# A change to a kernel

A Trainium2 kernel in raw Bass. Each change is traced through the code before it is run; then its result is given, and at the end why.

## The inputs

From the reference program:

~~~python
D_MODEL = 1024
BATCH = 1
SEQ = 512
DEPTH = 2
DEC_BATCH = 8
DEC_SEQ = 1
PAST_LEN = 256
PAGE_SIZE = 128
N_SUB = 3
POOL_WINDOWS = (2, 4, 8, 16)
POOL_GROUPS = 4
POOL_GROUP_DIM = D_MODEL // 16
POOL_WIDTH = POOL_GROUPS * POOL_GROUP_DIM
POOL_STATE = max(POOL_WINDOWS) - 1
HGRN_HEADS = 4
HGRN_K = 128
HGRN_V = D_MODEL // 16
HGRN_F_WIDTH = HGRN_HEADS * HGRN_K
HGRN_I_WIDTH = HGRN_HEADS * HGRN_V
HGRN_CHUNK = 64
F_FLOOR = 1e-30
N_HEADS = 8
N_KV_HEADS = 2
HEAD_DIM = 64
GROUP = N_HEADS // N_KV_HEADS
ATTN_WIDTH = N_HEADS * HEAD_DIM
KV_WIDTH = N_KV_HEADS * HEAD_DIM
IDX_HEADS = 4
IDX_DIM = 64
TOPK_MAX = 256
Q_BLOCK = 128
ROPE_THETA = 10000.0
ATTN_SCALE = HEAD_DIM ** -0.5
IDX_SCALE = (IDX_DIM * IDX_HEADS) ** -0.5
NEG_BIG = -1e30
N_BRANCH = 3
D_FF = 2816
EPS = 1e-6
IN_WIDTH = sum(IN_SPLITS)
kernel_name = 'hybrid_pool_hgrn2_dsa_macaron_step'
~~~

The reference program's inputs, by name, type and shape:

~~~text
x_prompt: float32 [1, 512, 1024]
x_sample: float32 [8, 1, 1024]
c_prompt: float32 [1, 1024]
c_sample: float32 [8, 1024]
cache_k: float32 [2, 20, 128, 2, 64]
cache_v: float32 [2, 20, 128, 2, 64]
cache_ki: float32 [2, 20, 128, 64]
page_table: int32 [8, 2]
state_pool: float32 [2, 8, 15, 256]
state_hgrn: float32 [2, 8, 4, 128, 64]
ada_w: float32 [2, 1024, 9216]
ada_b: float32 [2, 9216]
norm_g: float32 [2, 3, 1024]
ffn_wg: float32 [2, 2, 1024, 2816]
ffn_wu: float32 [2, 2, 1024, 2816]
ffn_wd: float32 [2, 2, 2816, 1024]
w_in: float32 [2, 1024, 5956]
pool_w: float32 [2, 4, 64, 64]
pool_scale: float32 [2, 256]
hgrn_lb: float32 [2, 512]
hgrn_onorm: float32 [2, 64]
q_norm: float32 [2, 64]
k_norm: float32 [2, 64]
w_ba: float32 [2, 256, 1024]
w_bb: float32 [2, 256, 1024]
w_bc: float32 [2, 512, 1024]
w_out: float32 [2, 1024, 1024]
~~~

## The kernel

This version passes the check below. Parts that the changes do not touch are left out, as marked.

~~~python
import numpy as np
import concourse.bass as bass
from concourse import mybir
from contextlib import ExitStack
F32 = mybir.dt.float32
F32R = mybir.dt.float32r
U32 = mybir.dt.uint32
I32 = mybir.dt.int32
ACT = mybir.ActivationFunctionType
ALU = mybir.AluOpType
AX = mybir.AxisListType
P = 128
DEPTH = 2
D_MODEL = 1024
KT = D_MODEL // P
SEQ = 512
NB = 8
COLS = SEQ + NB
HALF = COLS // 2
TT = SEQ // P
# ... lines 21 to 23 left out
N_SUB = 3
# ... lines 25 to 41 left out
EPS = 1e-6
F_FLOOR = 1e-30
PRIMED = 1
SLOT = 2048
ROT = 15
CC = 1 + NB
# ... lines 48 to 60 left out
LAYER_SLOTS = _at
USED = {name: used for name, _, used in SEGMENTS}
SLOTS = {name: n for name, n, _ in SEGMENTS}
ADA_CHUNKS = 4
ADA_N = 384
ADA_SLOTS = 2 * KT
ADA_Q = ADA_N // P
ADA_NORM = 4
# ... lines 69 to 75 left out
LAYER_MAIN = _at
# ... lines 77 to 180 left out
def build(nc, d):
    ctx = ExitStack()
    with ctx:
        cursor = [16512]
        def sb(name, shape, dt=F32, at=None):
            size = 4 * int(np.prod(shape[1:]))
            if at is None:
                at = cursor[0]
# ... lines 189 to 198 left out
        ada_w = [sb(f"ada_w{j}", [P, ADA_CHUNKS, ADA_N]) for j in range(2)]
# ... lines 200 to 204 left out
        cond = sb("cond", [P, KT, CC])
        ident = sb("ident", [P, P])
# ... lines 207 to 220 left out
        def area(name, shape, at, dt=F32):
            return sb(name, shape, dt, base + at)
        mid_hi = area("mid_hi", [P, UP[0], COLS], 0, F32R)
# ... lines 224 to 229 stand in the diff
        diag = area("diag", [P, COLS], 33024)
        norm_ms = area("norm_ms", [P, 4, TT + 1], 35104)
        rstd = area("rstd", [P, COLS], 39264)
# ... lines 233 to 318 left out
        gate_e = sb("gate_e", [P, EARLY_GATES, COLS], at=x_at)
        part = area("part", [P, 3, HALF], 79040)
        bank = [ctx.enter_context(nc.psum_tensor(f"bank{b}", [P, 512], F32)) for b in range(8)]
        ada_bank = bank[7]
        def sem(name):
            return ctx.enter_context(nc.semaphore(name))
        const_loaded = sem("const_loaded")
        x_loaded = sem("x_loaded")
        x_stored = sem("x_stored")
        x_restored = sem("x_restored")
        w_loaded = [sem(f"w_loaded{j}") for j in range(2)]
# ... lines 330 to 335 stand in the diff
        ada_turned = sem("ada_turned")
        ada_taken = sem("ada_taken")
        main_full = sem("main_full")
        main_taken = [sem(f"main_taken{b}") for b in range(4)]
# ... lines 340 to 345 stand in the diff
        diag_ready = sem("diag_ready")
        squared = sem("squared")
        root_ready = sem("root_ready")
# ... lines 349 to 396 left out
        def main_unit(l, stage, n=0):
# ... lines 398 to 403 left out
        def wait_side(eng, *key):
            n, b, _ = side_unit(*key)
            eng.wait_ge(side_full, n + 1)
            return bank[4 + b], side_taken[b]
        def wait_side_taken(eng, *key):
            n, b, use = side_unit(*key)
            eng.wait_ge(side_taken[b], use + 1)
        def main_use(l, stage, r=0):
            return (LAYER_MAIN * l + MAIN0[stage]) // 4 + r
        def slot_use(l, stage, r=0):
# ... lines 414 to 430 left out
        def newton_rsqrt(chain_, mean, rt, tmp, out):
            v = nc.vector
            chain_.link(v.reciprocal(rt, rt))
            chain_.link(v.tensor_tensor(tmp, rt, rt, ALU.mult))
            chain_.link(v.scalar_tensor_tensor(out=tmp, in0=tmp, scalar=-0.5, in1=mean, op0=ALU.mult, op1=ALU.mult))
            chain_.link(v.scalar_tensor_tensor(out=out, in0=tmp, scalar=1.5, in1=rt, op0=ALU.add, op1=ALU.mult))
        def rotate(eng, chain_, t, a, b):
            hw = HD // 2
            chain_.link(eng.tensor_tensor(a[:], rot[:, t], rot_ms[:, 3, t, :].unsqueeze(2).to_broadcast([P, ROT, HD]),
                                          ALU.mult))
            eng.tensor_tensor(b[:, :, 0:hw], a[:, :, hw:HD],
                              rope[:, t, 1, 0:hw].unsqueeze(1).to_broadcast([P, ROT, hw]), ALU.mult)
            eng.tensor_tensor(b[:, :, hw:HD], a[:, :, 0:hw],
                              rope[:, t, 1, hw:HD].unsqueeze(1).to_broadcast([P, ROT, hw]), ALU.mult)
            chain_.link(eng.tensor_tensor(rot[:, t], a[:], rope[:, t, 0, :].unsqueeze(1).to_broadcast([P, ROT, HD]),
                                          ALU.mult))
            return eng.tensor_tensor(rot[:, t], rot[:, t], b[:], ALU.add)
# ... lines 448 to 456 stand in the diff
                               ("gather_heads", gather_heads), ("page_table", page_ids),
                               ("ada_select", ada_select)):
                src = d[name]
                if name == "spread_idx":
# ... lines 461 to 469 stand in the diff
            def load_w(l, stage, r, j):
                use = slot_use(l, stage, r)
                sp.wait_ge(w_split[j], use + PRIMED)
                n = USED[stage]
# ... lines 474 to 483 stand in the diff
                for n, page in enumerate(pages):
                    sp.dma_start(dst[:, n // PAGES, n % PAGES, :],
                                 src[l, bass.ds(page, 1)].rearrange("o p n -> p (o n)")).then_inc(loaded, 16)
            def load_adas(sub, first, end):
                if sub < DEPTH * N_SUB:
                    with sp.Fori(first // 2, end // 2) as r:
                        for j in range(2):
                            load_ada(sub, r, j)
            for l in range(DEPTH):
                mix, after = N_SUB * l + 2, N_SUB * l + 3
                for stage, slots, _ in SEGMENTS:
                    early = 0
# ... lines 496 to 502 stand in the diff
                        load_adas(mix, 0, ADA_NORM)
                    elif stage == "up10":
                        load_adas(after, ADA_SLOTS - ADA_NORM, ADA_SLOTS)
                    elif stage == "merge":
                        load_adas(mix, KT, ADA_SLOTS)
                        load_adas(after, 0, KT + 2)
                        sp.wait_ge(index_used, INDEX_USES * (l + 1))
                        load_pages(l, ki_page, d["cache_ki"], ki_loaded)
                        load_adas(after, KT + 2, ADA_SLOTS - ADA_NORM)
                        sp.wait_ge(rotT_copied, l + 1)
                        sp.wait_ge(side_full, SIDE[(l, "logits", TT - 1, NH - 1)] + 1)
# ... lines 514 to 529 left out
            sp.wait_ge(x_updated, x_updates(DEPTH * N_SUB))
            for k in range(2):
                sp.dma_start(d["y"][:, 4 * k:4 * k + 4, :], x[:, 4 * k:4 * k + 4, :]).then_inc(stored, 16)
            sp.wait_ge(stored, 16 * (2 + DEPTH * STORES))
        @block.gpsimd
        def _(pool):
            for semaphore in primed:
                pool.sem_inc(semaphore, PRIMED)
            pool.memset(ones[:], 1.0).then_inc(setup_done, 1)
            pool.memset(h_hi[:, :, COLS:].bitcast(F32), 0.0).then_inc(setup_done, 1)
            pool.memset(h_lo[:, :, COLS:].bitcast(F32), 0.0).then_inc(setup_done, 1)
# ... lines 541 to 545 left out
            def square(sub, k):
                before = SQUARES * sub + 2 * k - 1
                if sub == 0:
                    if k == 0:
                        pool.wait_ge(x_loaded, 32)
# ... lines 551 to 554 left out
                else:
# ... lines 556 to 558 left out
                    pool.tensor_tensor(sq_sum[:], sq_sum[:], sq[:], ALU.add).then_inc(squared, 1)
            steps = Chain(pool, pool_step)
# ... lines 561 to 565 left out
            def rotary(l):
                pool.wait_ge(rot_scale_ready, l + 1)
                pool.wait_ge(rot_scaled, 5 * (l + 1))
                for t in range(ROT_DVE, TT + 1):
                    rotate(pool, steps, t, rot_c, rot_d).then_inc(rotated_pool, 1)
# ... lines 571 to 573 left out
            for l in range(DEPTH):
                for stage, slots, _ in SEGMENTS:
# ... lines 576 to 583 left out
                    if sub == N_SUB * l or sub == N_SUB * DEPTH:
                        with pool.Fori(0, slots // 2) as r:
# ... lines 586 to 594 left out
                                square(sub, k)
        @block.scalar
        def _(act):
# ... lines 598 to 604 stand in the diff
            def head(l, stage, r, j, filled):
                act.wait_ge(w_loaded[j], 16 * (slot_use(l, stage, r) + 1))
                if filled is not None:
                    act.wait_ge(main_full, filled)
                n = USED[stage]
                s.copy(w_hi[j][:, 0:n], raw[j][:, 0:n]).then_inc(head_split[j], 1)
            stages = [(l, name, n) for l in range(DEPTH) for name, n, _ in SEGMENTS]
            def head_after(l, stage, slot):
                filled = LAYER_MAIN * l + MAIN0[stage] + slot_end(stage, slot)
                at = [i for i, (l_, name, _) in enumerate(stages) if (l_, name) == (l, stage)][0]
                ahead = slot + 2
                if ahead >= stages[at][2]:
# ... lines 617 to 620 left out
            def down(l, stage):
                first = LAYER_MAIN * l + MAIN0[stage]
# ... lines 623 to 628 left out
            def ffn_up(l, stage, tiles):
                first = LAYER_MAIN * l + MAIN0[stage]
                def turn(r, last):
                    for j in range(2):
                        for hf in range(2):
                            use = main_use(l, stage, 2 * r + j)
                            wait_main(act, main_unit(l, stage, 8 * r + 4 * j + 2 * hf))
                            act.wait_ge(main_taken[2 * hf + 1], use + PRIMED)
                            s.activation(silu_g[:, hf, :], bank[2 * hf][:, 0:HALF], ACT.Silu)\
                             .then_inc(main_taken[2 * hf], 1)
                            act.wait_ge(main_taken[2 * hf + 1], use + 1 + PRIMED)
# ... lines 640 to 643 left out
                        else:
                            head(l, stage, r + 1, j, first + 4 * (2 * r + j + 1))
                with act.Fori(0, tiles // 2 - 1) as r:
                    turn(r, False)
                turn(tiles // 2 - 1, True)
            def norm(sub):
                l, j3 = divmod(sub, N_SUB)
                md = mod[sub % N_SUB]
# ... lines 652 to 657 stand in the diff
                act.wait_ge(scaled_ready, 9 * sub + 1)
                s.copy(h_hi[:, :, SEQ:COLS], h_s[:]).then_inc(h_hi_ready, 1)
                for k in range(KT):
# ... lines 661 to 663 left out
                if j3 == 1:
# ... lines 665 to 709 left out
            def last_token_unit(eng, l, n=23):
                unit = main_unit(l, "token", n)
                eng.wait_ge(main_taken[unit % 4], unit // 4 + 1 + PRIMED)
# ... lines 713 to 729 left out
            def rotary(l):
# ... lines 731 to 737 left out
                s.activation(rot_ms[:, 1], rot_ms[:, 0], ACT.Sqrt).then_inc(root_ready, 1)
# ... lines 739 to 757 left out
                        tile = 2 * slot + g // 2 + (EARLY_GATES // 2 if stage == "gates1" else 0)
# ... lines 759 to 761 left out
            def hgrn(l):
# ... lines 763 to 795 left out
                s.activation(o_ms[:, 1], o_ms[:, 0], ACT.Sqrt).then_inc(root_ready, 1)
# ... lines 797 to 843 left out
            def merge(l):
                def gates(unit0, tile0, slots, next_head):
                    for slot in range(slots):
                        for g in range(4):
                            wait_main(act, main_unit(l, "merge", unit0 + 4 * slot + g))
                            s.activation(gate_s[:, tile0 + 2 * slot + g // 2, half(g % 2)], bank[g][:, 0:HALF],
                                         ACT.Sigmoid).then_inc(main_taken[g], 1)
                        next_head(slot)
                def merged(r):
                    for n in range(2):
                        for hf in range(2):
                            act.wait_ge(mrg_ready, 16 * l + 4 * r + 2 * n + hf + 1 + PRIMED)
                            s.copy(mrg_hi[:, bass.ds(2 * r + n, 1), half(hf)].rearrange("p o n -> p (o n)"),
                                   part[:, 2, :]).then_inc(mrg_hi_ready, 1)
                act.wait_ge(mrg_ready, 16 * l + PRIMED)
# ... lines 859 to 864 left out
                first = LAYER_MAIN * l + MAIN0["merge"]
                def turn(r, last):
                    def next_head(slot):
                        if last:
                            head_after(l, "merge", 4 * (r - 1) + slot)
                        else:
                            ahead = slot + 2
                            head(l, "merge", 2 * (r - 1) + ahead // 2, ahead % 2,
                                 first + 24 * r + 8 + (4, 8, 12, 24)[slot] - 24)
                    act.wait_ge(mrg_ready, 16 * l + 4 * r + PRIMED)
                    gates(24 * r - 16, 0, 3, next_head)
                    merged(r)
                    next_head(3)
                with act.Fori(2, 3) as r:
# ... lines 879 to 886 stand in the diff
                    ffn_up(l, f"up0{p_}", UP[p_])
                    down(l, f"down0{p_}")
                norm(N_SUB * l + 1)
# ... lines 890 to 904 left out
                norm(N_SUB * l + 2)
# ... lines 906 to 909 left out
        def _(dve):
            v = nc.vector
            steps = Chain(dve, vector_step)
# ... lines 913 to 919 stand in the diff
            dve.wait_ge(lb_exp, 2)
            link(v.tensor_tensor(lb_tmp[:, 2], lb_tmp[:, 0], lb_tmp[:, 1], ALU.add))
            link(v.reciprocal(lb_tmp[:, 3], lb_tmp[:, 2]))
            link(v.tensor_tensor(lb_tmp[:, 0], lb_tmp[:, 0], lb_tmp[:, 3], ALU.mult))
            link(v.tensor_tensor(lb_tmp[:, 1], lb_tmp[:, 1], lb_tmp[:, 3], ALU.mult))
            link(v.tensor_tensor(lb_tmp[:, 1], lb_tmp[:, 0], lb_tmp[:, 1], ALU.add))
            link(v.tensor_tensor(lb[:, 0], lb_tmp[:, 0], lb_tmp[:, 0], ALU.subtract))
            link(v.tensor_tensor(lb[:, 1], lb_tmp[:, 1], lb_tmp[:, 0], ALU.subtract))
            link(v.tensor_scalar(lb_rest[:], lb[:], -1.0, 1.0, ALU.mult, ALU.add))
            def ada_rows(sub, hh):
                dve.wait_ge(ada_used[1], (ADA_SLOTS * sub + KT * (hh + 1)) // 2 + PRIMED)
                v.tensor_copy(ada_row[:], ada_bank[:, 0:ADA_N]).then_inc(ada_row_ready, 1)
            def ada_take(sub, hh):
                dve.wait_ge(ada_turned, 2 * sub + hh + 1)
                src = ada_bank[:, ADA_N:ADA_N + ADA_Q * ADA_CHUNKS * CC]
                tiles = "p (a h q) -> p h q a"
                v.tensor_tensor(mod[sub % N_SUB][:].rearrange("p (a h q) c -> p h q a c", h=2, q=ADA_Q)[:, hh],
                                src.rearrange("p (q a c) -> p q a c", q=ADA_Q, a=ADA_CHUNKS),
                                bc(ada_b[:, sub, :].rearrange(tiles, h=2, q=ADA_Q)[:, hh].unsqueeze(3),
                                   [P, ADA_Q, ADA_CHUNKS, CC]), ALU.add).then_inc(ada_taken, 1)
            def norm(sub):
                l, j3 = divmod(sub, N_SUB)
                md = mod[sub % N_SUB]
                dve.wait_ge(ada_taken, 2 * (sub + 1))
                link(v.scalar_tensor_tensor(out=md[:, 8:16, :], in0=md[:, 8:16, :], scalar=1.0,
                                            in1=bc(norm_g[:, sub, :].unsqueeze(2), [P, KT, CC]),
# ... lines 946 to 967 stand in the diff
                for k in range(KT + 1):
                    if k < KT:
                        v.scalar_tensor_tensor(out=scaled[:, k, :], in0=x[:, k, 0:SEQ], scalar=md[:, 8 + k, 0:1],
                                               in1=rstd[:, 0:SEQ], op0=ALU.mult, op1=ALU.mult)\
# ... lines 972 to 976 left out
                                        ALU.subtract).then_inc(h_lo_ready, 1)
                    else:
                        dve.wait_ge(h_hi_ready, 9 * sub + 1 + k)
# ... lines 980 to 985 stand in the diff
                        for hf in range(2):
                            use = main_use(l, stage, 2 * r + j)
                            n = count0 + 4 * r + 2 * j + hf
                            wait_main(dve, main_unit(l, stage, 8 * r + 4 * j + 2 * hf + 1))
                            dve.wait_ge(main_taken[2 * hf], use + 1 + PRIMED)
                            v.tensor_tensor(prod[:, hf, :], silu_g[:, hf, :], bank[2 * hf + 1][:, 0:HALF],
                                            ALU.mult).then_inc(main_taken[2 * hf + 1], 1)
                            dve.wait_ge(main_taken[2 * hf + 1], use + 1 + PRIMED)
                            dve.wait_ge(mid_hi_ready, n + 1)
                            at = bass.ds(2 * r + j, 1)
                            v.tensor_tensor(mid_lo[:, at, half(hf)].rearrange("p o n -> p (o n)"), prod[:, hf, :],
                                            mid_hi[:, at, half(hf)].rearrange("p o n -> p (o n)").bitcast(F32),
                                            ALU.subtract).then_inc(mid_lo_ready, 1)
            def residual(l, stage, sub, per_slot, slots):
# ... lines 1000 to 1003 left out
                with dve.Fori(0, slots // 2) as r:
                    steps.loop(r, links, slots // 2)
                    for n in range(tiles):
                        at = r * tiles + n
                        for hf in range(2):
# ... lines 1009 to 1018 left out
                            v.scalar_tensor_tensor(out=xs, in0=bank[b][:, 0:cols.stop - cols.start],
                                                   scalar=md[:, bass.ds(at + 16, 1), 0:1].rearrange("p o c -> p (o c)"),
                                                   in1=xs, op0=ALU.mult, op1=ALU.add).then_inc(main_taken[b], 1)
                        xs = x[:, bass.ds(at, 1), SEQ:COLS].rearrange("p o n -> p (o n)")
                        v.tensor_tensor(xs, xs, x_tmp[:], ALU.add).then_inc(x_updated, 1)
                        dve.wait_ge(x_updated, x0 + at + 1)
                    steps.end()
            def rotary(l):
                unit = main_unit(l, "token", 23)
                dve.wait_ge(main_taken[unit % 4], unit // 4 + 1 + PRIMED)
# ... lines 1029 to 1036 left out
                v.tensor_scalar(rot_ms[:, 0], rot_ms[:, 0], 1.0 / HD, EPS, ALU.mult, ALU.add).then_inc(ms_ready, 1)
                dve.wait_ge(root_ready, 5 * l + 3)
# ... lines 1039 to 1042 left out
                for t in range(ROT_DVE):
                    dve.wait_ge(rot_scaled, 5 * l + t + 1)
                    rotate(v, steps, t, rot_a, rot_b).then_inc(rotated, 1)
# ... lines 1046 to 1055 left out
            def hgrn(l):
# ... lines 1057 to 1063 left out
                def start(hd):
                    dve.wait_ge(main_taken[1], main_use(l, "hgrn", hd) + 1 + PRIMED)
                    dve.wait_ge(main_taken[3], main_use(l, "hgrn", hd) + 1 + PRIMED)
                    link(v.tensor_scalar(hf[:], hf[:], lb_rest[:, l, hd:hd + 1], lb[:, l, hd:hd + 1], ALU.mult, ALU.add))
                    v.tensor_scalar(hk[:], hf[:], -1.0, 1.0, ALU.mult, ALU.add).then_inc(pair_ready, 1)
# ... lines 1069 to 1155 left out
                v.tensor_scalar(o_ms[:, 0], o_ms[:, 0], 1.0 / HV, EPS, ALU.mult, ALU.add).then_inc(ms_ready, 1)
                dve.wait_ge(ms_ready, 2 * l + 2)
                dve.wait_ge(root_ready, 5 * l + 4)
# ... lines 1159 to 1174 left out
            def prompt_index(l, t):
                nk = (t + 1) * P
                for h in range(IDXH):
                    wait_side_taken(dve, l, "index", t, h)
                    v.scalar_tensor_tensor(out=score[:, 0:nk], in0=rel[h % 2][:, 0:nk], scalar=wi[:, t, h:h + 1],
                                           in1=causal[:, SEQ - nk:SEQ] if h == 0 else score[:, 0:nk],
                                           op0=ALU.mult, op1=ALU.add).then_inc(index_used, 1)
# ... lines 1182 to 1193 left out
            def prompt_attention(l, t):
# ... lines 1195 to 1224 left out
                sub, hh = N_SUB * l + 2 + t // 2, t % 2
# ... lines 1226 to 1283 left out
            def merge(l):
                def turn(r, gate):
                    group = projections_at(r)
                    for n in range(2):
                        for hf in range(2):
                            for b in range(3):
                                g = 6 * n + 3 * hf + b
                                wait_main(dve, main_unit(l, "merge", 4 * group + g))
                                if b == 0:
                                    dve.wait_ge(main_taken[3], main_use(l, "merge", group) + PRIMED)
# ... lines 1294 to 1296 left out
                                dve.wait_ge(main_taken[g % 4], main_use(l, "merge", group + g // 4) + 1 + PRIMED)
                            link(v.tensor_tensor(part[:, 0, :], part[:, 0, :], part[:, 1, :], ALU.add))
                            v.tensor_tensor(part[:, 2, :], part[:, 0, :], part[:, 2, :], ALU.add).then_inc(mrg_ready, 1)
                            dve.wait_ge(mrg_ready, 16 * l + 4 * r + 2 * n + hf + 1 + PRIMED)
                            dve.wait_ge(mrg_hi_ready, 16 * l + 4 * r + 2 * n + hf + 1)
                            at = bass.ds(2 * r + n, 1)
                            v.tensor_tensor(mrg_lo[:, at, half(hf)].rearrange("p o n -> p (o n)"), part[:, 2, :],
                                            mrg_hi[:, at, half(hf)].rearrange("p o n -> p (o n)").bitcast(F32),
                                            ALU.subtract).then_inc(mrg_lo_ready, 1)
                for r in range(2):
                    turn(r, lambda tile: (gate_e[:, 6 * r + tile] if 6 * r + tile < EARLY_GATES else gate_s[:, tile]))
                with dve.Fori(2, 4) as r:
                    steps.loop(r - 2, 4, 2)
# ... lines 1310 to 1319 stand in the diff
                    sub = N_SUB * l + 2 * f
                    norm(sub)
                    if f == 1 and sub + 1 < DEPTH * N_SUB:
                        ada_rows(sub + 1, 1)
                    for p_ in range(2):
# ... lines 1325 to 1328 left out
                        if f == 1 and p_ == 0 and sub + 1 < DEPTH * N_SUB:
# ... lines 1330 to 1350 left out
        def _(pe):
            mm = nc.tensor.matmul
            order = [0]
            def open_side(*key):
                n, b, use = side_unit(*key)
                assert n == order[0], (key, n, order[0])
                order[0] += 1
                if use > 0:
                    pe.wait_ge(side_taken[b], use)
                return bank[4 + b]
            def product(out, blocks, ws, xs):
                (wh, wl), (xh, xl) = ws, xs
                for n, (wb, xb) in enumerate(blocks):
                    mm(out, wh(wb), xh(xb), start=(n == 0), stop=False)
                    mm(out, wl(wb), xh(xb), start=False, stop=False)
                    last = mm(out, wh(wb), xl(xb), start=False, stop=(n == len(blocks) - 1))
# ... lines 1367 to 1373 left out
            def wait_slot(l, stage, r, j):
                pe.wait_ge(w_split[j], slot_use(l, stage, r) + 1 + PRIMED)
            def take_main(b, use):
# ... lines 1377 to 1389 stand in the diff
                pe.wait_ge(ada_row_ready, 2 * sub + hh + 1)
                for q in range(ADA_Q):
                    at = ADA_N + q * ADA_CHUNKS * CC
                    last = mm(ada_bank[:, at:at + ADA_CHUNKS * CC], ada_row[:, q * P:(q + 1) * P],
# ... lines 1394 to 1404 stand in the diff
                    cols = slice(t * P, (t + 1) * P) if t < TT else slice(COLS - P, COLS)
                    last = mm(out[:, t:t + 1], sq_sum[:, cols], ones[:, 0:1], start=True, stop=True)
                last.then_inc(side_full, 1)
                outs = [open_side(l, "norm", j3, n) for n in (1, 2)]
                pe.wait_ge(diag_ready, sub + 1)
# ... lines 1410 to 1417 stand in the diff
                for out, (wh, wl), (xh, xl) in zip(outs, w, xs):
                    mm(out, wh, xh, start=(k == 0), stop=False)
                    mm(out, wl, xh, start=False, stop=False)
                    last = mm(out, wh, xl, start=False, stop=(k == KT - 1))
# ... lines 1422 to 1438 left out
            def up_slot(l, stage, r, j):
                wait_slot(l, stage, r, j)
                use = main_use(l, stage, 2 * r + j)
# ... lines 1442 to 1464 left out
            def token_major(l):
# ... lines 1466 to 1474 left out
                for slot in range(7):
                    wait_slot(l, "token", slot // 2, slot % 2)
                    if slot == 0:
                        for u in range(3):
                            take_main(u, main_use(l, "token"))
                        for k in range(KT):
                            wait_h(N_SUB * l + 1, k)
# ... lines 1482 to 1507 left out
            def token_tile_wait(l, n):
                unit = main_unit(l, "token", n)
                pe.wait_ge(main_taken[unit % 4], unit // 4 + 1 + PRIMED)
# ... lines 1511 to 1565 left out
            def hgrn(l):
# ... lines 1567 to 1579 left out
                for hd in range(HH):
                    for n, h in enumerate(LEVELS):
# ... lines 1582 to 1593 left out
                        if hd == HH - 1 and 3 <= n < 3 + KT - ADA_NORM:
                            ada(N_SUB * l + 2, ADA_NORM + n - 3)
# ... lines 1596 to 1598 left out
                    for c in range(TT):
                        cs = slice(c * P, (c + 1) * P)
                        last = nc.tensor.transpose(out[:, cs], km[fin][:, cs], ident[:])
                    last.then_inc(side_full, 1)
                    vs = slice(hd * HV, (hd + 1) * HV)
                    out = open_side(l, "delta", hd)
                    wait_side_taken(pe, l, "kbT", hd)
                    for c in range(TT):
# ... lines 1607 to 1616 stand in the diff
                                  start=True, stop=True)
                    last.then_inc(side_full, 1)
                gates(l, "gates1", 0, 0, 0, (1,))
                out = open_side(l, "o_sample")
                pe.wait_ge(state_q_ready, l + 1)
                for b in range(NB):
                    last = mm(out[0:NB, 0:HIW], col_select[:, NB - 1 - b:2 * NB - 1 - b],
                              state_q[:, b].rearrange("p h v -> p (h v)"), start=(b == 0), stop=(b == NB - 1))
                last.then_inc(side_full, 1)
                gates(l, "gates1", 0, 1, 1)
# ... lines 1627 to 1645 left out
            def prompt_attention(l, t):
                nk = (t + 1) * P
                sub, hh = N_SUB * l + 2 + t // 2, t % 2
                for kind, h in attention_order():
# ... lines 1650 to 1659 left out
                    else:
                        wait_side_taken(pe, l, "probT", t, 2 * h)
                        wait_side_taken(pe, l, "probT", t, 2 * h + 1)
                        for i in range(2):
                            head = 2 * h + i
# ... lines 1665 to 1681 left out
            def sample_attention(l):
# ... lines 1683 to 1703 left out
                mm(out[0:NB, 0:LVIS], wi_sel[:], rel_s[:], start=True, stop=True).then_inc(side_full, 1)
# ... lines 1705 to 1718 left out
                mm(out[0:NB * NH, 0:LVIS], spread_heads[:], mask_s[:], start=False, stop=True).then_inc(side_full, 1)
# ... lines 1720 to 1734 left out
                mm(out[0:NB * NH, 0:P], own_prob[:], vals[0:NB, TT, :], start=False, stop=True).then_inc(side_full, 1)
                out = open_side(l, "s_oT")
                wait_side_taken(pe, l, "s_o")
                nc.tensor.transpose(out[:, 0:NB * NH], o_s[:], ident[0:NB * NH, 0:NB * NH]).then_inc(side_full, 1)
            def gates(l, stage, r, j, group, tiles=(0, 1)):
                wait_slot(l, stage, r, j)
                for a in tiles:
                    for hf in range(2):
                        b = 2 * a + hf
                        take_main(b, main_use(l, stage, group))
                        product(bank[b][:, 0:HALF], [(a * KT + k, k) for k in range(KT)], weights(j),
                                moving(h_hi, h_lo, hf)).then_inc(main_full, 1)
            def merge(l):
# ... lines 1748 to 1762 left out
                with pe.Fori(2, 4) as r:
                    for slot in range(3):
                        gates(l, "merge", 2 * (r - 1) + slot // 2, slot % 2, 6 * r - 4 + slot)
# ... lines 1766 to 1768 left out
                with pe.Fori(0, 2) as r:
                    for j in range(2):
                        wait_slot(l, "out", r, j)
                        for a in range(2):
                            for hf in range(2):
                                b = 2 * a + hf
# ... lines 1775 to 1787 stand in the diff
                    sub = N_SUB * l + 2 * f
                    norm(sub)
                    for p_ in range(2):
# ... lines 1791 to 1794 left out
                        if f == 1 and p_ == 0 and sub + 1 < DEPTH * N_SUB:
# ... lines 1796 to 1815 left out
def kernel(**inputs):
# ... lines 1817 to 1826 left out
    for l in range(DEPTH):
        at = LAYER_SLOTS * l
# ... lines 1829 to 1831 left out
        for f in (0, 1):
            g_b, u_b = blocks(a["ffn_wg"][l, f]), blocks(a["ffn_wu"][l, f])
            down = blocks(a["ffn_wd"][l, f])
            first = 0
# ... lines 1836 to 1849 left out
        gates = blocks(gl).reshape(P, N_SUB, KT, KT, P).transpose(0, 2, 1, 3, 4)
        gates = gates.reshape(P, 12, SLOT)
# ... lines 1852 to 1854 left out
        for stage, slots in order.items():
# ... lines 1856 to 1859 left out
    ada = a["ada_w"].reshape(DEPTH, KT, P, N_SUB, ADA_CHUNKS, 2, ADA_N).transpose(0, 3, 5, 1, 2, 4, 6)
    ada = ada.reshape(DEPTH * N_SUB * ADA_SLOTS, P, ADA_CHUNKS * ADA_N)
# ... lines 1862 to 1926 left out
~~~

## The check

Each version is built for the chip and then run in the instruction-level simulator with its race detector on. The run must end, and the outputs must be finite and agree with the reference within bounds. A version can fail by a data race, a semaphore race, a deadlock, NaN or inf, wrong values, a read of memory that it has not written, or a refusal by the build. The simulator fills memory that was never written with NaN and refuses most reads of bytes that still belong to an earlier tile.

## Change 1, to the kernel above

~~~diff
--- before.py
+++ after.py
@@ -224,6 +224,8 @@
         mid_lo = area("mid_lo", [P, UP[0], COLS], 24960, F32R)
         silu_g = area("silu_g", [P, 2, HALF], 49920)
         prod = area("prod", [P, 2, HALF], 52000)
+        ada_first = [area(f"ada_first{n}", [P, ADA_CHUNKS, ADA_N], at) for n, at in enumerate(
+            [6144 * n for n in range(5)] + [41984 + 6144 * n for n in range(3)] + [70720, 76864])]
         sq = area("sq", [P, COLS], 66560)
         sq_sum = area("sq_sum", [P, COLS], 68640)
         scaled = area("scaled", [P, KT, SEQ], 16640)
@@ -330,6 +332,7 @@
         head_split = [sem(f"head_split{j}") for j in range(2)]
         w_split = [sem(f"w_split{j}") for j in range(2)]
         ada_loaded = [sem(f"ada_loaded{j}") for j in range(2)]
+        ada_first_loaded = [sem(f"ada_first_loaded{n}") for n in range(len(ada_first))]
         ada_used = [sem(f"ada_used{j}") for j in range(2)]
         ada_taken0 = sem("ada_taken0")
         ada_row_ready = sem("ada_row_ready")
@@ -340,6 +343,7 @@
         side_full = sem("side_full")
         side_taken = [sem(f"side_taken{b}") for b in range(3)]
         setup_done = sem("setup_done")
+        cond_loaded = sem("cond_loaded")
         cond_ready = sem("cond_ready")
         lb_exp = sem("lb_exp")
         x_updated = sem("x_updated")
@@ -448,9 +452,11 @@
         block = ctx.enter_context(nc.Block())
         @block.sync
         def _(sp):
-            sp.dma_start(cond[:], d["cond"]).then_inc(const_loaded, 16)
-            for k in range(2):
-                sp.dma_start(x[:, 4 * k:4 * k + 4, :], d["x"][:, 4 * k:4 * k + 4, :]).then_inc(x_loaded, 16)
+            sp.dma_start(cond[:], d["cond"]).then_inc(cond_loaded, 16)
+            def load_first(n):
+                sp.dma_start(ada_first[n][:].rearrange("p a n -> p (a n)"), d["ada"][n]).then_inc(ada_first_loaded[n], 16)
+            for n in range(2):
+                load_first(n)
             for name, tile in (("ada_b", ada_b), ("norm_g", norm_g), ("ident", ident), ("hgrn_lb", lb),
                                ("pool_scale", pool_scale), ("col_select", col_select),
                                ("spread_idx", spread_idx), ("spread_heads", spread_heads),
@@ -461,9 +467,14 @@
                     src = src.rearrange("b (c h) -> b c h", h=IDXH)
                 sp.dma_start(tile[:], src).then_inc(const_loaded, 16)
             sp.dma_start(onorm[:], d["hgrn_onorm"].partition_broadcast(P)).then_inc(const_loaded, 16)
-            def load_ada(sub, r, j):
+            for k in range(2):
+                sp.dma_start(x[:, 4 * k:4 * k + 4, :], d["x"][:, 4 * k:4 * k + 4, :]).then_inc(x_loaded, 16)
+            for n in range(2, len(ada_first)):
+                load_first(n)
+            def load_ada(sub, r, j, place_is_new=False):
                 use = sub * (ADA_SLOTS // 2) + r
-                sp.wait_ge(ada_used[j], use + PRIMED)
+                if not place_is_new:
+                    sp.wait_ge(ada_used[j], use + PRIMED)
                 sp.dma_start(ada_w[j][:].rearrange("p a n -> p (a n)"),
                              d["ada"][bass.ds(sub * ADA_SLOTS + 2 * r + j, 1)].rearrange("o p n -> p (o n)"))\
                   .then_inc(ada_loaded[j], 16)
@@ -474,10 +485,13 @@
                 sp.dma_start(raw[j][:, 0:n],
                              d["w"][bass.ds(l * LAYER_SLOTS + SLOT0[stage] + 2 * r + j, 1), :, 0:n]
                              .rearrange("o p n -> p (o n)")).then_inc(w_loaded[j], 16)
-            with sp.Fori(0, ADA_SLOTS // 2) as r:
+            for r in range(len(ada_first) // 2, ADA_SLOTS // 2):
                 for j in range(2):
-                    load_ada(0, r, j)
-            sp.wait_ge(const_loaded, 16 * 13)
+                    load_ada(0, r, j, place_is_new=(r == len(ada_first) // 2))
+                if r == len(ada_first) // 2:
+                    for j in range(2):
+                        load_w(0, "up00", 0, j)
+            sp.wait_ge(const_loaded, 16 * 12)
             pages = [sp.value_load(page_ids[0:1, n:n + 1], min_val=0, max_val=d["cache_k"].shape[1] - 1)
                      for n in range(NB * PAGES)]
             def load_pages(l, dst, src, loaded):
@@ -496,7 +510,8 @@
                     if stage in ("up00", "token", "up10", "merge"):
                         early = 1
                         for j in range(2):
-                            load_w(l, stage, 0, j)
+                            if l > 0 or stage != "up00":
+                                load_w(l, stage, 0, j)
                     if stage == "up00":
                         load_adas(N_SUB * l + 1, 0, ADA_NORM)
                     elif stage == "token":
@@ -598,7 +613,8 @@
             steps = Chain(act, scalar_step)
             s = nc.scalar
             load_sp = act.dma_start
-            act.wait_ge(const_loaded, 16 * 13)
+            act.wait_ge(setup_done, 3)
+            act.wait_ge(cond_loaded, 16)
             s.activation(cond[:], cond[:], ACT.Silu).then_inc(cond_ready, 1)
             act.wait_ge(lb_exp, 1)
             s.activation(lb_tmp[:, 0:2, :], lb_tmp[:, 0:2, :], ACT.Exp).then_inc(lb_exp, 1)
@@ -652,6 +668,9 @@
                 s.activation(sqrt_warm[:], ones[:, 0:1], ACT.Sqrt)
                 wait_side_taken(act, l, "norm", j3, 0)
                 s.activation(norm_ms[:, 1], norm_ms[:, 0], ACT.Sqrt).then_inc(root_ready, 1)
+                if sub == 0:
+                    for j in range(2):
+                        head(0, "up00", 0, j, None)
                 roots[0] += 1
                 if j3 == 1:
                     mixer_loads(l)
@@ -879,8 +898,6 @@
                     turn(r, False)
                 turn(3, True)
             hf_t = hf
-            for j in range(2):
-                head(0, "up00", 0, j, None)
             for l in range(DEPTH):
                 norm(N_SUB * l)
                 for p_ in range(2):
@@ -913,7 +930,8 @@
             link = steps.link
             def bc(ap, shape):
                 return ap.to_broadcast(shape)
-            dve.wait_ge(const_loaded, 16 * 13)
+            v.memset(ada_bank[:], 0.0).then_inc(ada_taken0, 1)
+            dve.wait_ge(const_loaded, 16 * 12)
             link(v.tensor_tensor(lb_tmp[:, 2], lb[:, 0], lb[:, 1], ALU.max))
             link(v.tensor_tensor(lb_tmp[:, 0], lb[:, 0], lb_tmp[:, 2], ALU.subtract))
             v.tensor_tensor(lb_tmp[:, 1], lb[:, 1], lb_tmp[:, 2], ALU.subtract).then_inc(lb_exp, 1)
@@ -946,22 +964,8 @@
                                             op0=ALU.add, op1=ALU.mult))
                 if j3 != 1:
                     link(v.tensor_scalar(md[:, 16:24, :], md[:, 16:24, :], 0.5, None, ALU.mult))
-                src, done = wait_side(dve, l, "norm", j3, 0)
-                v.tensor_scalar(norm_ms[:, 0], src[:, 0:TT + 1], 1.0 / D_MODEL, EPS, ALU.mult, ALU.add)\
-                 .then_inc(done, 1)
-                wait_side_taken(dve, l, "norm", j3, 0)
-                dve.wait_ge(root_ready, 5 * l + (1, 2, 5)[j3])
-                newton_rsqrt(steps, norm_ms[:, 0], norm_ms[:, 1], norm_ms[:, 2], norm_ms[:, 3])
-                v.tensor_tensor(diag[:, 0:SEQ].rearrange("p (t n) -> p t n", t=TT), bc(ident[:].unsqueeze(1), [P, TT, P]),
-                                bc(norm_ms[:, 3, 0:TT].unsqueeze(2), [P, TT, P]), ALU.mult)
-                v.tensor_scalar(diag[:, SEQ:COLS], ident[:, P - NB:P], norm_ms[:, 3, TT:TT + 1], None, ALU.mult)\
-                 .then_inc(diag_ready, 1)
-                src, done = wait_side(dve, l, "norm", j3, 2)
-                v.tensor_copy(rstd[:, SEQ:COLS], src[:, 0:NB]).then_inc(done, 1)
-                src, done = wait_side(dve, l, "norm", j3, 1)
-                v.tensor_copy(rstd[:, 0:SEQ], src[:, 0:SEQ]).then_inc(done, 1)
-                for n in (1, 2):
-                    wait_side_taken(dve, l, "norm", j3, n)
+                if sub > 0:
+                    statistics(sub)
                 link(v.tensor_tensor(h_s[:], x[:, :, SEQ:COLS], md[:, 8:16, 1:CC], ALU.mult))
                 link(v.tensor_tensor(h_s[:], h_s[:], bc(rstd[:, SEQ:COLS].unsqueeze(1), [P, KT, NB]), ALU.mult))
                 v.tensor_tensor(h_s[:], h_s[:], md[:, 0:8, 1:CC], ALU.add).then_inc(scaled_ready, 1)
@@ -980,6 +984,24 @@
                         v.scalar_tensor_tensor(out=h_lo[:, k - 1, 0:SEQ], in0=scaled[:, k - 1, :],
                                                scalar=md[:, k - 1, 0:1], in1=h_hi[:, k - 1, 0:SEQ].bitcast(F32),
                                                op0=ALU.add, op1=ALU.subtract).then_inc(h_lo_ready, 1)
+            def statistics(sub):
+                l, j3 = divmod(sub, N_SUB)
+                src, done = wait_side(dve, l, "norm", j3, 0)
+                v.tensor_scalar(norm_ms[:, 0], src[:, 0:TT + 1], 1.0 / D_MODEL, EPS, ALU.mult, ALU.add)\
+                 .then_inc(done, 1)
+                wait_side_taken(dve, l, "norm", j3, 0)
+                dve.wait_ge(root_ready, 5 * l + (1, 2, 5)[j3])
+                newton_rsqrt(steps, norm_ms[:, 0], norm_ms[:, 1], norm_ms[:, 2], norm_ms[:, 3])
+                v.tensor_tensor(diag[:, 0:SEQ].rearrange("p (t n) -> p t n", t=TT), bc(ident[:].unsqueeze(1), [P, TT, P]),
+                                bc(norm_ms[:, 3, 0:TT].unsqueeze(2), [P, TT, P]), ALU.mult)
+                v.tensor_scalar(diag[:, SEQ:COLS], ident[:, P - NB:P], norm_ms[:, 3, TT:TT + 1], None, ALU.mult)\
+                 .then_inc(diag_ready, 1)
+                src, done = wait_side(dve, l, "norm", j3, 2)
+                v.tensor_copy(rstd[:, SEQ:COLS], src[:, 0:NB]).then_inc(done, 1)
+                src, done = wait_side(dve, l, "norm", j3, 1)
+                v.tensor_copy(rstd[:, 0:SEQ], src[:, 0:SEQ]).then_inc(done, 1)
+                for n in (1, 2):
+                    wait_side_taken(dve, l, "norm", j3, n)
             def ffn_up(l, stage, tiles, count0):
                 with dve.Fori(0, tiles // 2) as r:
                     for j in range(2):
@@ -1310,10 +1332,11 @@
                     turn(r, lambda tile: gate_s[:, tile])
                     steps.end()
                 dve.wait_ge(x_restored, 32 * (l + 1))
-            v.memset(ada_bank[:], 0.0).then_inc(ada_taken0, 1)
             for hh in range(2):
                 ada_rows(0, hh)
                 ada_take(0, hh)
+                if hh == 0:
+                    statistics(0)
             mids = 0
             for l in range(DEPTH):
                 for f in range(2):
@@ -1377,13 +1400,18 @@
                 pe.wait_ge(main_taken[b], use + PRIMED)
             def ada(sub, n):
                 j, k = n % 2, n % KT
-                pe.wait_ge(ada_loaded[j], 16 * (ADA_SLOTS * sub // 2 + n // 2 + 1))
+                if sub == 0 and n < len(ada_first):
+                    pe.wait_ge(ada_first_loaded[n], 16)
+                    src = ada_first[n]
+                else:
+                    pe.wait_ge(ada_loaded[j], 16 * (ADA_SLOTS * sub // 2 + n // 2 + 1 - len(ada_first) // 2))
+                    src = ada_w[j]
                 if sub + n == 0:
                     pe.wait_ge(ada_taken0, 1)
                 elif k == 0:
                     pe.wait_ge(ada_taken, 2 * sub + n // KT)
                 for a in range(ADA_CHUNKS):
-                    last = mm(ada_bank[32 * a:32 * a + CC, 0:ADA_N], cond[:, k, :], ada_w[j][:, a, :],
+                    last = mm(ada_bank[32 * a:32 * a + CC, 0:ADA_N], cond[:, k, :], src[:, a, :],
                               start=(k == 0), stop=(k == KT - 1))
                 last.then_inc(ada_used[j], 1)
             def ada_turn(sub, hh):
@@ -1394,11 +1422,16 @@
                               ada_select[:].rearrange("p a c -> p (a c)"), start=True, stop=True)
                 last.then_inc(ada_turned, 1)
             def norm(sub):
-                l, j3 = divmod(sub, N_SUB)
-                first = ADA_SLOTS - ADA_NORM if j3 == 2 else 0
+                first = ADA_SLOTS - ADA_NORM if sub % N_SUB == 2 else 0
                 beside = [n for n in range(first, first + ADA_NORM) if sub + 1 < DEPTH * N_SUB]
                 for n in beside[:2]:
                     ada(sub + 1, n)
+                if sub > 0:
+                    statistics(sub)
+                for n in beside[2:]:
+                    ada(sub + 1, n)
+            def statistics(sub):
+                l, j3 = divmod(sub, N_SUB)
                 out = open_side(l, "norm", j3, 0)
                 pe.wait_ge(squared, SQUARES * (sub + 1))
                 for t in range(TT + 1):
@@ -1410,8 +1443,6 @@
                 for out, cols in zip(outs, (slice(0, SEQ), slice(SEQ, COLS))):
                     mm(out[:, 0:cols.stop - cols.start], ones[:], diag[:, cols], start=True, stop=True)\
                         .then_inc(side_full, 1)
-                for n in beside[2:]:
-                    ada(sub + 1, n)
             def wait_h(sub, k):
                 pe.wait_ge(h_lo_ready, 9 * sub + k + 2)
             def split_products(outs, k, w, xs):
@@ -1607,10 +1638,9 @@
                         last = mm(out[:, c * HV:(c + 1) * HV], kbT[:, c, :], h_i[:, c, vs], start=True, stop=True)
                     last.then_inc(side_full, 1)
                 outputs(HH - 1)
+                gates(l, "gates1", 0, 0, 0, (0,))
                 pe.wait_ge(state_loaded, 32 * (l + 1))
                 for j in range(4):
-                    if j == 3:
-                        gates(l, "gates1", 0, 0, 0, (0,))
                     out = open_side(l, "i_bcast", j)
                     for i in range(2):
                         last = mm(out[:, i * HIW:(i + 1) * HIW], row_select[:, 2 * j + i, :], h_i[0:NB, TT, :],
@@ -1775,13 +1805,16 @@
                                 take_main(b, main_use(l, "out", 2 * r + j))
                                 product(bank[b][:, 0:HALF], [(a * KT + k, k) for k in range(KT)], weights(j),
                                         moving(mrg_hi, mrg_lo, hf)).then_inc(main_full, 1)
-            pe.wait_ge(const_loaded, 16 * 13)
             pe.wait_ge(cond_ready, 1)
-            pe.wait_ge(setup_done, 3)
             for n in range(ADA_SLOTS):
                 ada(0, n)
+                if n == KT - 1:
+                    pe.wait_ge(const_loaded, 16 * 12)
+                    pe.wait_ge(setup_done, 3)
                 if n % KT == KT - 1:
                     ada_turn(0, n // KT)
+                if n == ADA_SLOTS - ADA_NORM - 1:
+                    statistics(0)
             mids = 0
             for l in range(DEPTH):
                 for f in range(2):
~~~

### Trace

1. The diff, hunk by hunk.
- `ada_first`: ten [P, 4, 384] F32 tiles (6144 bytes per partition) laid over the shared area.
- Ten `ada_first_loaded` semaphores and `cond_loaded`.
- SP start: cond gets its own semaphore, two first loads lead, consts follow, then x, then eight more first loads. `load_ada` can skip its wait.
- SP loop: r = 5..7 for `ada_w`, with the `up00` weights after r = 5. `const_loaded` drops to 12.
- SP stages: `load_w(0, "up00", 0, j)` is not repeated.
- ACT: waits `setup_done` and `cond_loaded`; `head(0, "up00", ...)` moves into `norm(0)`.
- DVE: the memset of bank 7 goes first; `statistics` is split out and for sub 0 runs between the two ada halves.
- PE: `ada` source and count, `statistics`, start waits.
- PE hgrn: `gates(l, "gates1", 0, 0, 0, (0,))` moves ahead of the `i_bcast` loop.

2. Places of `ada_first`. They cover 0–30720, 41984–60416 and 70720–83008.
- Live during the first ada phase: `diag` 33024–35104, `norm_ms` 35104–35184 (4·5·4 bytes), `rstd` 39264–41344, `sq` 66560–68640, `sq_sum` 68640–70720.
- None overlaps: 30720 ≤ 33024, 41344 ≤ 41984, 60416 ≤ 66560, and `sq_sum` ends exactly at 70720.
- Areas declared in lines 233–318 are left out, as is the size behind `base`. 83008 passes the printed end of `part` (79040 + 3120 = 82160) by 848 bytes.

3. Later writers over those bytes. `scaled` spans 16640–33024 and so overlaps `ada_first[2..4]`. Could DVE write it while PE still reads?
- DVE's `norm(0)` begins with `dve.wait_ge(ada_taken, 2 * (sub + 1))`, that is 2. Its second increment is `ada_take(0, 1)`, which waits `ada_turned` ≥ 2.
- That increment is on the last matmul of `ada_turn(0, 1)`, after n = 15. The Trainium skill's TensorE page says matmuls start and complete in program order, so every `ada_first` read is over.
- PE waited for each DMA through `ada_first_loaded[n]`, so the DMA writes are ordered as well.
- `mid_hi`, `silu_g` and `prod` come after `main_full` from later PE work, which is later still.

4. Const count. Names printed: ada_b, norm_g, ident, hgrn_lb, pool_scale, col_select, spread_idx, spread_heads, gather_heads, page_table, ada_select make 11; onorm makes 12. With cond gone, 16·12 is the full total, so no partial count can satisfy the wait.

5. Does ACT now touch constants without `const_loaded`?
- Its Silu follows `cond_loaded` ≥ 16, the whole of that DMA. It then waits `lb_exp` ≥ 1, whose first increment comes from DVE after DVE waited `const_loaded` ≥ 192. Later constant reads are ordered through DVE.
- `ones` for `sqrt_warm` is covered by `setup_done` ≥ 3.

6. Counts for ada, with `ADA_SLOTS` = 16 and ten first tiles.
- n = 0..9 wait for their own semaphores. n = 10: 16·(0 + 5 + 1 − 5) = 16, the first `ada_w[0]` load (r = 5). n = 14: 16·3 = 48, the third (r = 7).
- sub 1, n = 0: 16·(8 + 1 − 5) = 64, the fourth. sub 5, n = 15 (j = 1): 16·(40 + 7 + 1 − 5) = 688 = 16·43; total loads per j are 3 + 5·8 = 43.
- Reuse: r = 6 waits `ada_used[j]` ≥ 7, so six uses plus the prime, and the sixth is the r = 5 tile. Skipping the wait at r = 5 is sound because `ada_w` has no earlier tenant. Only one load per j is in flight, so the shared semaphore is not blurred.

7. PE start. Is bank 7 written before the memset? `ada(0, 0)` waits `ada_taken0` ≥ 1, and the memset is now DVE's first instruction. `cond_ready` orders cond. `ada_select` and `ones` are first used after n = 7, where `const_loaded` and `setup_done` are waited for.

8. A cycle around `statistics(0)`?
- PE does n = 0..7, then `ada_turn(0, 0)` once DVE's `ada_rows(0, 0)` sees `ada_used[1]` ≥ 5 (n = 1, 3, 5, 7 plus the prime). n = 8 waits `ada_taken` ≥ 1. After n = 11 PE enters `statistics(0)`.
- DVE, after `ada_take(0, 0)`, waits there for `side_full`; PE gives it once `squared` is complete. ACT's Sqrt gives `root_ready` = 1, matching 5·0 + 1. DVE gives `diag_ready`, PE the two broadcasts.
- DVE goes on to `ada_rows(0, 1)` and waits for n = 15, which PE now issues. The two orders match.
- n = 8..11 are partial sums in bank 7, while the statistics use banks 4–6, so no zero region is shared. `order[0]` still meets the norm units first.

9. Could the moved `head` starve this? It follows the Sqrt, so it does not hold `root_ready`. It waits `w_loaded[j]` ≥ 16, issued by SP after r = 5 with only the primed `w_split` in front. `squared` for sub 0 comes from Pool after `x_loaded` ≥ 32; x is issued before any SP wait that depends on PE. Where Pool calls `square(0, k)` relative to its first weight split is left out (lines 571–594); a split first would close a ring, and nothing printed shows that.

10. Norm arithmetic for sub 0. `rstd` is read by `h_s` after `statistics(0)` ended with `wait_side_taken` for units 1 and 2, so the DVE read-after-write has its semaphore. `newton_rsqrt` keeps its links. The closures `statistics` are defined before any call, though after `norm`. PE's `norm(0)` issues `ada(1, 0..3)`; the first waits `ada_taken` ≥ 2.

11. The SP repeat guard: `if l > 0 or stage != "up00"` skips exactly the loads already made, so `slot_use` counts stay in step, and `early = 1` remains.

12. The gates move in hgrn. Main units keep their order, since `i_bcast` uses side banks only. `take_main` on banks 0 and 1 needs hgrn's last main use released, and `start(hd)` on DVE works long before. Does `wait_slot(l, "gates1", 0, 0)` depend on consumers of `i_bcast` 0..2? ACT's order there (763–843) is left out. `head_after` runs two slots ahead on `main_full` of the preceding stage, which points to that head coming before the sample part. No ring is shown.

13. Weighing. Every count and order that can be followed closes. The riskiest new access is the `ada_first` overlay under `scaled`, closed by `dve.wait_ge(ada_taken, 2 * (sub + 1))`. What remains is a hidden area tile used early (a race), the hidden Pool order of step 9 (a hang) and the hidden ACT order before gates1 (a hang). The forecast is a pass.

Verdict before the run: it passes the check (chance of passing: 80 in 100).

### Result

The version passed the check.

## Why change 1 passed

A near version deadlocked:

~~~text
DeadlockException: Deadlock detected!
simulate(): machine quiescent with 35 timeline(s) still parked — deadlock:
  core 0 I-10402: parked on SemWait { wait: SyncWait { sync_type: semaphore, id: 141, ant_name: Some("diag_ready"), wait_mode: sem_ge_imm, wait_value: Some(1), wait_reg: None }, receive_overhead_ns: 29 }
  core 0 I-1837: parked on SemWait { wait: SyncWait { sync_type: semaphore, id: 106, ant_name: Some("head_split0"), wait_mode: sem_ge_reg, wait_value: None, wait_reg: Some("Pool_tmp_1834") }, receive_overhead_ns: 35 }
[cut]
~~~

From that version to this one (the hunks that bear on the fault; 6 others are left out):

~~~diff
--- before.py
+++ after.py
@@ -490,5 +489,8 @@
                 for j in range(2):
                     load_ada(0, r, j, place_is_new=(r == len(ada_first) // 2))
-            sp.wait_ge(const_loaded, 16 * 13)
+                if r == len(ada_first) // 2:
+                    for j in range(2):
+                        load_w(0, "up00", 0, j)
+            sp.wait_ge(const_loaded, 16 * 12)
             pages = [sp.value_load(page_ids[0:1, n:n + 1], min_val=0, max_val=d["cache_k"].shape[1] - 1)
                      for n in range(NB * PAGES)]
@@ -509,5 +511,6 @@
                         early = 1
                         for j in range(2):
-                            load_w(l, stage, 0, j)
+                            if l > 0 or stage != "up00":
+                                load_w(l, stage, 0, j)
                     if stage == "up00":
                         load_adas(N_SUB * l + 1, 0, ADA_NORM)
@@ -665,4 +669,7 @@
                 wait_side_taken(act, l, "norm", j3, 0)
                 s.activation(norm_ms[:, 1], norm_ms[:, 0], ACT.Sqrt).then_inc(root_ready, 1)
+                if sub == 0:
+                    for j in range(2):
+                        head(0, "up00", 0, j, None)
                 roots[0] += 1
                 if j3 == 1:
@@ -892,6 +899,4 @@
                 turn(3, True)
             hf_t = hf
-            for j in range(2):
-                head(0, "up00", 0, j, None)
             for l in range(DEPTH):
                 norm(N_SUB * l)
@@ -1801,12 +1806,13 @@
                                 product(bank[b][:, 0:HALF], [(a * KT + k, k) for k in range(KT)], weights(j),
                                         moving(mrg_hi, mrg_lo, hf)).then_inc(main_full, 1)
-            pe.wait_ge(const_loaded, 16 * 13)
             pe.wait_ge(cond_ready, 1)
-            pe.wait_ge(setup_done, 3)
             for n in range(ADA_SLOTS):
                 ada(0, n)
+                if n == KT - 1:
+                    pe.wait_ge(const_loaded, 16 * 12)
+                    pe.wait_ge(setup_done, 3)
                 if n % KT == KT - 1:
                     ada_turn(0, n // KT)
-                if n == KT - 1:
+                if n == ADA_SLOTS - ADA_NORM - 1:
                     statistics(0)
             mids = 0
~~~

The place most easily broken is the start-up ring through `statistics(0)`. PE needs `diag_ready`, DVE first needs `root_ready`, and ACT gives that only at its Sqrt in `norm(0)`.

In the near version ACT ran `head(0, "up00", 0, j, None)` before `norm(0)`, so it waited on `w_loaded`. SP issued that load only after the r = 5..7 loads. The r = 6 load waits `ada_used[j]` ≥ 7, which for j = 0 needs n = 10, and PE had stopped in `statistics(0)` after n = 7. That closes the ring.

The message fits: one wait parks on `diag_ready` 1, and a Pool register wait parks on `head_split0`. The waits of ACT, DVE and SP are in the cut part, so their places are likely rather than printed.

Here `head` stands after the Sqrt, so `root_ready` comes first; by the code that alone breaks the ring. `load_w(0, "up00", 0, j)` after r = 5 also breaks it, since only primed waits precede it. Moving `statistics(0)` to n = 11 alone would not: r = 7 needs `ada_used[0]` ≥ 8, hence n = 12. Each edit singly: not run.

The rule, from the code: on in-order queues, nothing ahead of a signal may wait on work behind its consumer.

On a chip. No chip run of this version is shown, and a pass in the simulator leaves that open.

The trace in hindsight. The forecast was right. Steps 8 and 9 decided it: "It follows the Sqrt, so it does not hold `root_ready`", with the `up00` load behind primed waits only.

Step 2 (areas in lines 233–318), step 9 (Pool lines 571–594) and step 12 (ACT lines 763–843, with "points to" a guess) rested on left-out lines. The pass settles all three for this run in the simulator. The near message also bears on step 9: PE waits `squared` before `diag_ready`, so Pool had finished sub 0's squares, and its `head_split0` wait did not hold them back.

To carry over. When start-up work such as a norm's statistics is moved earlier, list on each in-order queue the waits ahead of every signal it needs, and follow weight loads back to the buffer releases they stand behind.
